# A change to a kernel

A Trainium2 kernel in raw Bass. Each change is traced through the code before it is run; then its result is given, and at the end why.

## The inputs

From the reference program:

~~~python
D_MODEL = 1024
BATCH = 1
SEQ = 1024
DEPTH = 2
GRID_W = 64
CTX_LEN = 256
N_MIXERS = 3
N_MOD = 6
EPS = 1e-6
F32 = jnp.float32
GLA_HEADS = 4
GLA_DK = D_MODEL // 2
GLA_DV = D_MODEL
GLA_HK = GLA_DK // GLA_HEADS
GLA_HV = GLA_DV // GLA_HEADS
GLA_GATE_RANK = 16
GLA_TAU = 16.0
GLA_CHUNK = 64
GLA_IN = 2 * GLA_DK + 2 * GLA_DV
MLA_HEADS = 8
MLA_NOPE = 128
MLA_ROPE = 64
MLA_QK = MLA_NOPE + MLA_ROPE
MLA_V = 128
MLA_Q_RANK = 256
MLA_KV_RANK = 128
MLA_IN = MLA_Q_RANK + MLA_KV_RANK + MLA_ROPE
MLA_QBLOCK = 128
ROPE_THETA = 10000.0
SSM_INNER = 2 * D_MODEL
SSM_HEADDIM = 64
SSM_HEADS = SSM_INNER // SSM_HEADDIM
SSM_STATE = 128
SSM_GROUPS = 4
SSM_CONV = 3
SSM_CHUNK = 64
SSM_BC = SSM_GROUPS * SSM_STATE
SSM_XBC = SSM_INNER + 2 * SSM_BC
SSM_IN = SSM_INNER + SSM_XBC + 2 * SSM_HEADS
FFN_HIDDEN = 2816
FFN_CONV = 3
N_GLA = len(range(0, DEPTH, N_MIXERS))
N_MLA = len(range(1, DEPTH, N_MIXERS))
N_SSM = len(range(2, DEPTH, N_MIXERS))
~~~

The reference program's inputs, by name, type and shape:

~~~text
x: float32 [1, 1024, 1024]
c: float32 [1, 1024]
ctx: float32 [1, 256, 1024]
c_ctx: float32 [1024]
ada_w: float32 [2, 1024, 6144]
ada_b: float32 [2, 6144]
norm_mix_w: float32 [2, 1024]
norm_ffn_w: float32 [2, 1024]
ffn_w_up: float32 [2, 1024, 5632]
ffn_conv_w: float32 [2, 3, 5632]
ffn_conv_b: float32 [2, 5632]
ffn_w_down: float32 [2, 2816, 1024]
gla_w_in: float32 [1, 1024, 3072]
gla_w_g1: float32 [1, 2, 1024, 16]
gla_w_g2: float32 [1, 2, 16, 512]
gla_b_g: float32 [1, 2, 512]
gla_norm_w: float32 [1, 256]
gla_w_out: float32 [1, 1024, 1024]
mla_w_in: float32 [1, 1024, 448]
mla_q_a_norm: float32 [1, 256]
mla_w_uq: float32 [1, 256, 1536]
mla_kv_a_norm: float32 [1, 128]
mla_w_ukv: float32 [1, 128, 2048]
mla_q_norm: float32 [1, 192]
mla_k_norm: float32 [1, 192]
mla_w_out: float32 [1, 1024, 1024]
ssm_w_in: float32 [0, 1024, 5184]
ssm_conv_w: float32 [0, 3, 3072]
ssm_conv_b: float32 [0, 3072]
ssm_dt_bias: float32 [0, 2, 32]
ssm_a_log: float32 [0, 2, 32]
ssm_d: float32 [0, 32]
ssm_norm_w: float32 [0, 2048]
ssm_w_out: float32 [0, 2048, 1024]
~~~

## The kernel

This version passes the check below. Parts that the changes do not touch are left out, as marked.

~~~python
from contextlib import ExitStack, contextmanager
import numpy as np
import concourse.bass as bass
from concourse import mybir
F32 = mybir.dt.float32
F32R = mybir.dt.float32r
ACT = mybir.ActivationFunctionType
ALU = mybir.AluOpType
AX = mybir.AxisListType
P = 128
D = 1024
KD = D // P
CTX, SEQ = 256, 1024
T = CTX + SEQ
NT = T // P
EPS = 1e-6
BANK = 512
KB = 1024
GH, GDK, GDV = 4, 128, 256
# ... lines 20 to 27 stand in the diff
FH = 2816
FT = FH // P
ALL = ((0, 256), (256, 512), (768, 512))
LATENT = ((CTX, 512), (CTX + 512, 512))
BOTH_SEQ = ((0, CTX, 1), (CTX, T, 0))
LATENT_SEQ = ((CTX, T, 0),)
def lead(groups):
# ... lines 35 to 37 left out
class Chip:
    def __init__(self, nc, ctx):
# ... lines 40 to 42 left out
        self.psf = self.ps[:, :, :].rearrange("p b n -> p (b n)")
        self.total = self.at("squares_total", 218, [P, T])
    def at(self, name, kb, shape, dt=F32):
        self.n += 1
        return self.nc.alloc_sbuf_tensor_at(f"{name}_{self.n}", shape, dt, offset=int(kb * KB))
# ... lines 48 to 60 left out
def modulation(c, cT_d, adaw_d, adab_d, normw_d, ones_d, x, x_d, total):
# ... lines 62 to 67 left out
    c.q_scale = c.at("q_scale", 20.5, [P, 2 * GH])
# ... lines 69 to 77 left out
    small, cond_ready, rows, row_copied, turned, mod_ready, eps_set = c.sems(
        "small", "cond_ready", "rows", "row_copied", "turned", "mod_ready", "eps_set")
# ... lines 80 to 84 left out
    with c.stage() as block:
# ... lines 86 to 95 left out
        def _(act):
# ... lines 97 to 99 left out
            act.activation(cond_hi[:, :, :], act_cond[:, :, :], ACT.Copy).then_inc(cond_set, 1)
            def high(i, s):
                act.wait_ge(w_in[s], (i + 1) * 16)
                act.wait_ge(rows, i * R + s + 1)
                for k in (0, HALF):
                    act.activation(w_hi[:, s, k:k + HALF, :], w[:, s, k:k + HALF, :], ACT.Copy
                                   ).then_inc(w_hi_set, 1)
            def copy(i, s):
                act.wait_ge(rows, i * R + s + R + 1)
                act.activation(row[:, s, :], c.ps[0:2, s, :], ACT.Copy).then_inc(row_copied, 1)
# ... lines 110 to 121 left out
        def _(pool):
# ... lines 123 to 125 left out
            for k in range(KD):
                for t, m in ALL:
                    pool.wait_ge(summed, n + 1)
                    pool.tensor_tensor(sq[:, 0:m], x[:, k, t:t + m], x[:, k, t:t + m], ALU.mult
                                       ).then_inc(squared, 1)
                    pool.wait_ge(squared, n + 1)
                    pool.tensor_tensor(total[:, t:t + m], total[:, t:t + m], sq[:, 0:m], ALU.add
# ... lines 133 to 135 left out
        def _(pe):
# ... lines 137 to 148 left out
            def turn(i, s):
# ... lines 150 to 154 left out
                mm.then_inc(turned, 1)
# ... lines 156 to 165 left out
        def _(dve):
            dve.memset(c.eps[:, :], EPS).then_inc(eps_set, 1)
            dve.memset(c.q_scale[:, 0:GH], GDK ** -0.5).then_inc(eps_set, 1)
            dve.memset(c.q_scale[:, GH:2 * GH], 1.0).then_inc(eps_set, 1)
# ... lines 170 to 181 left out
            def add_bias(i, s):
                n = i * R + s
                dve.wait_ge(turned, i * R + s + 1)
                dve.tensor_tensor(
# ... lines 186 to 188 left out
                    ALU.add).then_inc(mod_ready, 1)
# ... lines 190 to 199 left out
def normalise(c, block, layer, which, x, h_hi, h_lo, kb, first, seqs, total=None):
# ... lines 201 to 217 left out
    def _(act):
# ... lines 219 to 229 left out
        for k in range(KD):
# ... lines 231 to 238 left out
            act.activation(h_hi[:, k, span], full[:, k % 2, span], ACT.Copy).then_inc(hi_set, 1)
    @block.vector
    def _(dve):
        dve.scalar_tensor_tensor(gain[:, :, :], c.mod[:, base + 8:base + 16, :], 1.0,
                                 c.normw[:, 2 * layer + which, :].unsqueeze(2).broadcast_to([P, KD, 2]),
                                 ALU.add, ALU.mult).then_inc(gain_set, 1)
        for k in range(KD if summing else 0):
# ... lines 246 to 248 left out
            else:
                dve.wait_ge(added, k)
                dve.tensor_tensor(total[:, span], total[:, span], wide[:, k % 2, span],
                                  ALU.add).then_inc(added, 1)
        def scale(k):
            if k >= 2:
                dve.wait_ge(shifted, len(seqs) * (k - 1))
            dve.tensor_tensor(wide[:, k % 2, span], x[:, k, span], rstd[:, span],
                              ALU.mult).then_inc(scaled, 1)
# ... lines 258 to 274 left out
def project(c, block, w_d, tiles, kt, x_hi, x_lo, groups, kb, evacuate, on="scalar", beside=None,
# ... lines 276 to 295 left out
    def _(pool):
        pool.sem_inc(split, 2)
        with pool.Fori(0, tiles // 2, 1) as i:
            for s in range(2):
# ... lines 300 to 302 left out
                pool.tensor_scalar(w_hi[:, s, :, :], raw[:, s, :, :], 1.0, 1.0, ALU.mult,
                                   ALU.mult).then_inc(hi_set, 1)
# ... lines 305 to 372 left out
    def _(eng):
        eng.sem_inc(read, 2)
        def tile(i, s):
            eng.wait_ge(done, i * 2 + s + 3)
            if beside is not None and on == "vector":
                eng.wait_ge(copied[s], (i + 1) * 16)
            evacuate(eng, i * 2 + s, c.psf[:, 3 * s * BANK + pad:3 * s * BANK + pad + n]).then_inc(read, 1)
        if squares is None:
            with eng.Fori(0, tiles // 2, 1) as i:
                for s in range(2):
                    tile(i, s)
        else:
            _, sq, total = squares
            def add(m, slot):
                eng.wait_ge(squared, m + 1)
                eng.wait_ge(summed, m + 2)
                eng.tensor_tensor(total[:, span], total[:, span], sq[:, slot, span], ALU.add
                                  ).then_inc(summed, 1)
            eng.sem_inc(summed, 1)
            eng.memset(total[:, span], 0.0).then_inc(summed, 1)
            tile(0, 0)
            with eng.Fori(0, tiles // 2 - 1, 1) as i:
                tile(i, 1)
                add(i * 2, 0)
                tile(i + 1, 0)
                add(i * 2 + 1, 1)
            tile(tiles // 2 - 1, 1)
            add(tiles - 2, 0)
            add(tiles - 1, 1)
# ... lines 402 to 404 left out
def gla_low_rank(c, block, wg1_d, h_hi, h_lo, g1, kb, psum_read):
# ... lines 406 to 415 left out
    def _(pool):
        pool.memset(g1[:, :], 1.0).then_inc(ones_set, 1)
        pool.wait_ge(w_in, 16)
        pool.tensor_scalar(w_hi[:, :, :], raw[:, :, :], 1.0, 1.0, ALU.mult, ALU.mult).then_inc(hi_set, 1)
# ... lines 420 to 423 left out
    def _(pe):
        pe.wait_ge(split, 1)
        pe.wait_ge(*psum_read)
        for t, m in ALL:
            for k in range(KD):
                for a, b in split_passes(w_hi, w_lo, h_hi, h_lo):
                    mm = pe.matmul(c.psf[0:64, pad + t:pad + t + m], a[:, k, :], b[:, k, t:t + m],
# ... lines 431 to 434 left out
    def _(act):
        act.wait_ge(done, 1)
        act.wait_ge(ones_set, 1)
        for q in (0, 32):
            act.activation(g1[q:q + RANK, :], c.psf[q:q + RANK, pad:pad + T], ACT.Copy).then_inc(read, 1)
def gla_values(c, wvr_d, vr_d, h_hi, h_lo):
# ... lines 441 to 449 left out
    with c.stage() as block:
# ... lines 451 to 457 left out
        def _(pool):
            pool.sem_inc(split, 2)
            with pool.Fori(0, tiles // 2, 1) as i:
                for s in range(2):
# ... lines 462 to 464 left out
                    pool.tensor_scalar(w_hi[:, s, :, :], raw[:, s, :, :], 1.0, 1.0, ALU.mult,
                                       ALU.mult).then_inc(hi_set, 1)
# ... lines 467 to 485 left out
        def _(act):
# ... lines 487 to 489 left out
            def evacuate(i, function):
                for u in range(2 * NT):
# ... lines 492 to 496 left out
                    act.dma_start(vr_d[u % NT, :, bass.ds((i * 2 + u // NT) * W, W)],
                                  out[:, q, :]).then_inc(stored[q], 16)
            with act.Fori(0, tiles // 4, 1) as i:
                evacuate(i, ACT.Copy)
            with act.Fori(tiles // 4, tiles // 2, 1) as i:
                evacuate(i, ACT.Silu)
            for q in range(RING):
# ... lines 504 to 512 stand in the diff
    att = c.at("att", 179, [P, 2, P])
    kt = c.at("k_turned", 180, [P, 2, P])
    x = c.at("gate", 181, [P, GH * GDK])
    u1 = c.at("gate_log", 183, [P, GH * GDK])
# ... lines 517 to 545 stand in the diff
    with c.stage() as block:
        @block.sync
        def _(sp):
            for dst, src in ((tree_raw[:, :], tree_d), (mask[:, :, :], mask_d), (w2[:, :], w2_d)):
                sp.dma_start(dst, src).then_inc(small, 16)
            sp.dma_start(v[:, :, :], vr_d[:, :, 0:D].rearrange("t p n -> p t n")).then_inc(v_in, 16)
        @block.gpsimd
        def _(pool):
            pool.wait_ge(small, 48)
            pool.tensor_scalar(tree[:, :, :], tree_raw[:, :].rearrange("p (a b) -> p a b", a=2), 1.0, 1.0,
                               ALU.mult, ALU.mult).then_inc(tree_set, 1)
            pool.wait_ge(tree_set, 1)
            def body(pool, s, chunk, nxt, prev):
                for u in range(U):
                    d, h = divmod(u, GH)
                    pool.wait_ge(e_set, s * U + (u + 1))
# ... lines 562 to 570 stand in the diff
            pe.sem_inc(turned, 2)
            pe.sem_inc(tree_done, 2)
            pe.sem_inc(o_done, 2)
            pe.sem_inc(ks_done, 2)
            pe.wait_ge(tree_set, 1)
            pe.wait_ge(v_in, 16)
            pe.wait_ge(s_set, U)
            def gate(s, d):
                q = 32 * d
                pe.wait_ge(g1_copied, s * 2 + (d + 1))
                pe.matmul(c.psf[:, GATE_PS:GATE_PS + BANK], g1s[q:q + RANK + 1, :],
                          w2[q:q + RANK + 1, :], start=True, stop=True).then_inc(gate_done, 1)
            def decay(s, u):
                d, h = divmod(u, GH)
                pe.wait_ge(lg_split, s * 2 + (d + 1))
                pe.wait_ge(e_set, s * U + u)
                for n, a in enumerate((lg_hi, lg_lo)):
                    for t in range(0, NBLK * P, BANK):
                        m = min(BANK, NBLK * P - t)
                        mm = pe.matmul(c.psf[:, E_PS + t:E_PS + t + m], a[:, d, h * P:(h + 1) * P],
                                       tree[:, d, t:t + m], start=(n == 0), stop=(n == 1))
                mm.then_inc(e_done, 1)
            def products(s, u, chunk):
# ... lines 594 to 600 stand in the diff
                              start=True, stop=True)
                pe.matmul(c.psf[:, TREE_PS + DIAG * P:TREE_PS + (DIAG + 1) * P],
                          kd[u % 2][:, DIAG * P:(DIAG + 1) * P], qk[:, h, bass.ds(chunk[d] * P, P)],
# ... lines 604 to 610 stand in the diff
                pe.wait_ge(o_added, s * U + (u + 1))
                pe.wait_ge(s_set, s * U + (u + U))
                pe.wait_ge(qs_set, s * U + (u + 1))
                pe.matmul(c.psf[:, O_PS:O_PS + GDV], qs[:, u % 2, :], state[:, u, :],
                          start=True, stop=False)
                pe.wait_ge(att_set, s * U + (u + 1))
                vc = v[:, bass.ds(chunk[d], 1), h * GDV:(h + 1) * GDV]
                pe.matmul(c.psf[:, O_PS:O_PS + GDV], att[:, u % 2, :], vc, start=False,
                          stop=True).then_inc(o_done, 1)
                pe.wait_ge(kt_set, s * U + (u + 1))
                pe.matmul(c.psf[:, KS_PS:KS_PS + GDV], kt[:, u % 2, :], vc, start=True,
                          stop=True).then_inc(ks_done, 1)
# ... lines 623 to 627 left out
            def body(pe, s, chunk, nxt, prev):
                for u in range(U):
                    products(s, u, chunk)
                    if u + 2 < U:
                        decay(s, u + 2)
                    elif nxt:
                        decay(s + 1, u + 2 - U)
                    if nxt and u in (2, 6):
                        pe.wait_ge(kt_set, s * U + (u + 1))
                        gate(s + 1, u // 4)
                    if u:
                        output(s, u - 1, chunk)
                    elif prev:
                        output(s + (-1), U - 1, prev)
            steps(pe, body)
            output(NT - 1, U - 1, (NT - 1, 2))
# ... lines 644 to 649 stand in the diff
                    act.wait_ge(gate_done, d if begins(s) else s * 2 + d - 1)
                act.activation(g1s[q:q + 32, :], g1[q:q + 32, bass.ds(chunk[d] * P, P)], ACT.Copy
                               ).then_inc(g1_copied, 1)
            def gate_copy(s, d):
                act.wait_ge(gate_done, s * 2 + (d + 1))
                act.wait_ge(lg_set, s * 2 + d)
                act.activation(x[:, :], c.psf[:, GATE_PS:GATE_PS + BANK], ACT.Copy).then_inc(gate_read, 1)
# ... lines 657 to 660 left out
                act.activation(u1[:, :], u1[:, :], ACT.Ln, bias=1.0).then_inc(log_set, 1)
            def gate_high(s, d):
                act.wait_ge(lg_set, s * 2 + (d + 1))
                if not begins(s):
                    act.wait_ge(e_done, s * U + (d * GH - GH))
                act.activation(lg_hi[:, d, :], lg[:, :], ACT.Copy).then_inc(lgh_set, 1)
            def decay(s, u):
# ... lines 668 to 675 stand in the diff
            gate_input(0, 1, (0, 1))
            for d in range(2):
                gate_copy(0, d)
                gate_log(0, d)
                gate_high(0, d)
            decay(0, 0)
            decay(0, 1)
            def body(act, s, chunk, nxt, prev):
                for u in range(U):
                    act.wait_ge(turned, s * U + (u + 3))
# ... lines 686 to 691 stand in the diff
                        decay(s + 1, u + 2 - U)
                    if nxt and u in (1, 5):
                        gate_input(s + 1, u // 4, nxt)
                    if nxt and u in (2, 6):
                        gate_copy(s + 1, u // 4)
                    if nxt and u in (3, 7):
                        gate_log(s + 1, u // 4)
                    if nxt and u == 4:
                        gate_high(s + 1, 0)
                    if prev and u == 0:
                        gate_high(s, 1)
            steps(act, body)
# ... lines 704 to 709 stand in the diff
            def gate_negative(s, d):
                dve.wait_ge(gate_read, s * 2 + (d + 1))
                dve.wait_ge(lg_set, s * 2 + d)
                dve.scalar_tensor_tensor(u1[:, :], x[:, :], -1.0, x[:, :], ALU.mult, ALU.min
                                         ).then_inc(neg_set, 1)
            def gate_sum(s, d):
                dve.wait_ge(log_set, s * 2 + (d + 1))
                dve.wait_ge(lgh_set, s * 2 + d)
                dve.wait_ge(lg_split, s * 2 + d)
                dve.scalar_tensor_tensor(lg[:, :], x[:, :], 0.0, u1[:, :], ALU.min, ALU.subtract
                                         ).then_inc(lg_set, 1)
            def gate_low(s, d):
                dve.wait_ge(lgh_set, s * 2 + (d + 1))
                dve.tensor_tensor(lg_lo[:, d, :], lg[:, :], lg_hi[:, d, :].bitcast(F32),
                                  ALU.subtract).then_inc(lg_split, 1)
            def query(s, u, chunk):
                d, h = divmod(u, GH)
                qc = qk[:, h, bass.ds(chunk[d] * P, P)]
                dve.wait_ge(e_set, s * U + (u + 1))
                dve.wait_ge(tree_done, s * U + (u + 1))
                dve.tensor_tensor(
# ... lines 731 to 754 stand in the diff
                dve.wait_ge(o_done, s * U + (u + 3))
                dve.wait_ge(o_added, s * U + 1)
                dve.tensor_tensor(oc, c.psf[:, O_PS:O_PS + GDV].unsqueeze(1), oc, ALU.add
                                  ).then_inc(o_added, 1)
                dve.wait_ge(ks_done, s * U + (u + 3))
                dve.wait_ge(s_set, s * U + U)
                dve.wait_ge(fade_set, s * U + (u + 1))
                dve.scalar_tensor_tensor(state[:, u, :], state[:, u, :], fade[:, u % 4:u % 4 + 1],
                                         c.psf[:, KS_PS:KS_PS + GDV], ALU.mult, ALU.add
                                         ).then_inc(s_set, 1)
            for d in range(2):
# ... lines 766 to 773 stand in the diff
                        query(s, u + 1, chunk)
# ... lines 775 to 788 stand in the diff
                        gate_sum(s + 1, u // 4)
                    if nxt and u == 4:
# ... lines 791 to 797 stand in the diff
    gnorm = c.at("gnorm", 141, [P, GDV])
    ms = c.at("mean_square", 142, [P, 2, GH])
    rs = c.at("o_rstd", 142.25, [P, 2, GH])
    junk = c.at("squares", 143, [P, GH, GDV])
    r = c.at("r", 147, [P, 2, D])
    y = c.at("y", 155, [P, 2, D])
    small, squared, logged, rs_set, normed, gated, turned, hi_set, lo_set = c.sems(
        "small", "squared", "logged", "rs_set", "normed", "gated", "y_turned", "y_hi_set", "y_lo_set")
    r_in = [c.sem(f"r_in{s}") for s in range(2)]
    def tiles(eng, ahead, behind):
        ahead(0, 0)
        with eng.Fori(0, NT // 2 - 1, 1) as i:
# ... lines 810 to 817 left out
    def _(sp):
        sp.dma_start(gnorm[:, :], gnorm_d.broadcast_to([P, GDV])).then_inc(small, 16)
    @block.scalar
    def _(act):
        act.preload_act_table_set("natural_log_exp_and_others")
        act.sem_inc(squared, GH)
        def sums(i, s):
# ... lines 825 to 827 left out
            for h in range(GH):
                act.wait_ge(squared, t * GH + (h + 1))
                act.activation(junk[:, h, :].unsqueeze(1), o[:, bass.ds(t, 1), h * GDV:(h + 1) * GDV],
                               ACT.Square, accum_out=ms[:, s, h:h + 1]).then_inc(squared, 1)
            act.wait_ge(squared, t * GH + 2 * GH)
            act.wait_ge(normed, t * GH + GH)
# ... lines 834 to 837 left out
        def high(i, s):
            t = i * 2 + s
            for half in range(2):
                act.wait_ge(turned, t * 2 + (half + 5))
                act.activation(y_hi[:, 4 * half:4 * half + 4, bass.ds(t * P, P)],
                               c.ps[:, 6 + half, :].rearrange("p (k t) -> p k t", t=P),
                               ACT.Copy).then_inc(hi_set, 1)
        tiles(act, sums, high)
    @block.vector
    def _(dve):
        dve.sem_inc(gated, 2)
        dve.sem_inc(lo_set, 2)
        dve.sem_inc(normed, 2 * GH)
        dve.wait_ge(small, 16)
        def norm(i, s):
            t = i * 2 + s
            dve.wait_ge(turned, t * 2 + 2)
            dve.wait_ge(rs_set, t + 1)
            for h in range(GH):
                w = slice(h * GDV, (h + 1) * GDV)
                dve.scalar_tensor_tensor(y[:, s, w].unsqueeze(1), o[:, bass.ds(t, 1), w],
                                         rs[:, s, h:h + 1], gnorm[:, :].unsqueeze(1), ALU.mult, ALU.mult
                                         ).then_inc(normed, 1)
            dve.wait_ge(r_in[s], (i + 1) * 16)
            dve.wait_ge(normed, t * GH + 3 * GH)
            dve.tensor_tensor(y[:, s, :], y[:, s, :], r[:, s, :], ALU.mult).then_inc(gated, 1)
        def low(i, s):
            t = i * 2 + s
            for half in range(2):
                at = slice(4 * half, 4 * half + 4)
                dve.wait_ge(hi_set, t * 2 + (half + 1))
                dve.tensor_tensor(y_lo[:, at, bass.ds(t * P, P)],
                                  c.ps[:, 6 + half, :].rearrange("p (k t) -> p k t", t=P),
                                  y_hi[:, at, bass.ds(t * P, P)].bitcast(F32), ALU.subtract
                                  ).then_inc(lo_set, 1)
        tiles(dve, norm, low)
    def turn(pe, t):
        if t == 0:
            pe.sem_inc(turned, 4)
        pe.wait_ge(gated, t + 3)
        for half in range(2):
# ... lines 879 to 882 left out
            mm.then_inc(turned, 1)
    return turn, lo_set, 2
def ffn(c, block, layer, h_hi, h_lo, resid, groups, seqs, wup_d, conv_d, wdn_d, out_d, ready):
# ... lines 886 to 914 left out
    def u(half):
        return c.psf[:, 3 * half * BANK + pad:3 * half * BANK + pad + n]
    def tiles(eng, body):
        body(eng, 0, 0, False)
        body(eng, 1, 1, True)
        with eng.Fori(1, FT // 2, 1) as i:
# ... lines 921 to 937 left out
    def _(pool):
        pool.sem_inc(up_split, 2)
        pool.sem_inc(dn_split, 1)
        with pool.Fori(0, FT // 2, 1) as i:
            for s in range(2):
                f = i * 2 + s
                for half in range(2):
# ... lines 945 to 947 left out
                    pool.tensor_scalar(up_hi[:, half, :, :], up_raw[:, half, :, :], 1.0, 1.0,
                                       ALU.mult, ALU.mult).then_inc(up_hi_set, 1)
# ... lines 950 to 962 left out
    def _(pe):
# ... lines 964 to 988 left out
        def body(pe, f, s, with_down):
            if not with_down:
                return first_tile()
            step, j = 0, 0
            for half in range(2):
                pe.wait_ge(up_split, f * 2 + (half + 3))
                pe.wait_ge(u_read, f * 2 + (half + 1))
                at = 3 * half * BANK + pad
                for t, w in groups:
                    for k in range(KD):
                        mm = up(half, k, at, t, w)
                        if t == groups[-1][0] and k == KD - 1:
                            mm.then_inc(up_done, 1)
                        while j < ND and place[j] == step:
                            if j == 0:
                                pe.wait_ge(lo_set, f + 1)
                                pe.wait_ge(dn_split, f + 1)
                            down(f - 1, 1 - s, j)
                            j += 1
                        step += 1
                    at += w
# ... lines 1010 to 1015 left out
    def _(act):
        act.wait_ge(small, 16)
        def centre(f, half):
            act.wait_ge(up_done, f * 2 + (half + 3))
            act.activation(y[:, half, span], u(half), ACT.Identity,
                           scale=cw[:, bass.ds(f * 8 + (half * 4 + 1), 1)],
                           bias=cw[:, bass.ds(f * 8 + (half * 4 + 3), 1)]).then_inc(centred, 1)
        with act.Fori(0, FT // 2, 1) as i:
            for s in range(2):
# ... lines 1025 to 1032 left out
                act.activation(act_hi[:, s, span], y[:, 0, span], ACT.Copy).then_inc(hi_set, 1)
    @block.vector
    def _(dve):
# ... lines 1036 to 1057 left out
        def add(f, j):
# ... lines 1059 to 1066 left out
        def body(dve, f, s, with_down):
            if with_down:
                for j in range(in_gate):
                    add(f - 1, j)
            dve.wait_ge(lo_set, f + 1)
            convolve(f, 0)
            if with_down:
                for j in range(in_gate, ND):
                    add(f - 1, j)
            convolve(f, 1)
            dve.wait_ge(silu_set, f + 1)
            dve.wait_ge(u_read, f * 2 + 4)
            if len(seqs) > 1:
                dve.wait_ge(tap0, f * 2 + 2)
            dve.tensor_tensor(y[:, 0, span], y[:, 0, span], y[:, 1, span], ALU.mult).then_inc(mult_set, 1)
            dve.wait_ge(hi_set, f + 1)
            dve.tensor_tensor(act_lo[:, s, span], y[:, 0, span], act_hi[:, s, span].bitcast(F32),
                              ALU.subtract).then_inc(lo_set, 1)
# ... lines 1085 to 1095 left out
def gla_layer(c, a, x0):
    h_hi = c.at("h0_hi", 101, [P, KD, T], F32R)
    h_lo = c.at("h0_lo", 141, [P, KD, T], F32R)
    qk = c.at("qk", 21, [P, 2 * GH, T])
# ... lines 1100 to 1119 left out
def add_projection(c, block, w_d, y_hi, y_lo, resid, groups, seqs, layer, kb, load, total, ready=None,
# ... lines 1121 to 1124 left out
    def evacuate(dve, m, ps):
        for a, b, j in seqs:
            r = resid[:, bass.ds(m, 1), a:b]
            last = dve.scalar_tensor_tensor(
                r, ps[:, a - first:b - first].unsqueeze(1),
                c.mod[:, bass.ds(m + (layer * 48 + 2 * KD), 1), j:j + 1], r, ALU.mult, ALU.add)
            if b < T:
                last.then_inc(added, 1)
        return last
    project(c, block, w_d, KD, KD, y_hi, y_lo, groups, kb, evacuate, on="vector", beside=load,
            squares=(resid, sq, total), ready=ready, tokens=tokens)
# ... lines 1136 to 1144 left out
def mla_latents(c, a, raw, cq_hi, cq_lo, ckv, ckv_hi, ckv_lo, k_pe, pe_sq, rope, norms, half):
# ... lines 1146 to 1159 left out
    with c.stage() as block:
# ... lines 1161 to 1167 left out
        def _(act):
# ... lines 1169 to 1178 left out
            act.activation(pe_sq[:, :], c.psf[:, A:A + T], ACT.Copy).then_inc(copied, 1)
            act.wait_ge(folded, 1)
            act.activation(k_pe[:, :], c.psf[:, B:B + T], ACT.Copy).then_inc(copied, 1)
# ... lines 1182 to 1201 left out
        def _(dve):
# ... lines 1203 to 1206 left out
            for j in range(2):
                dve.scalar_tensor_tensor(full[:, j, lat], raw[:, j, lat], qa[:, j:j + 1], rstd[:, 0, lat],
                                         ALU.mult, ALU.mult).then_inc(full_set, 1)
# ... lines 1210 to 1220 left out
        def _(pool):
            for j in range(3):
                pool.wait_ge(full_set, j + 1)
                dst, src = (cq_hi[:, j, :], full[:, j, lat]) if j < 2 else (ckv_hi[:, :], ckv[:, :])
                pool.tensor_scalar(dst, src, 1.0, 1.0, ALU.mult, ALU.mult).then_inc(hi_set, 1)
# ... lines 1226 to 1233 left out
def attention(c, a, cq_hi, cq_lo, ckv, ckv_hi, ckv_lo, k_pe, pe_sq, rope, norms, o2):
# ... lines 1235 to 1267 left out
    (s_done, max_set, neg_set, p_set, inv_set, normed, turned, pth_set, ptl_set, pv_done, o_set) = c.sems(
# ... lines 1269 to 1287 left out
    with c.stage() as block:
# ... lines 1289 to 1298 left out
        def _(pool):
            with pool.Fori(0, MH // 2, 1) as i:
                for slot in range(2):
# ... lines 1302 to 1322 left out
                    pool.tensor_tensor(kp[:, :], k_pe[:, :], rstd[:, :], ALU.mult).then_inc(kp_set, 1)
# ... lines 1324 to 1331 left out
                    for part in range(2):
                        pool.wait_ge(dve_read, h * NV + (5 + 2 * part))
                        pool.nop(nofuse=True)
                        pool.tensor_scalar(q_hi[:, 1, part * BANK:(part + 1) * BANK], q_turn[:, :], 1.0, 1.0,
                                           ALU.mult, ALU.mult).then_inc(q_pe_hi_set, 1)
                        pool.wait_ge(q_sq_set, h * 4 + (2 * part + 2))
                        pool.tensor_tensor(q_sq[0:ROPE, 0, :], q_sq[0:ROPE, 0, :], q_sq[0:ROPE, 1, :],
                                           ALU.add).then_inc(q_added, 1)
        @block.tensor
        def _(pe):
# ... lines 1342 to 1399 left out
            def turn_p(h, t, n):
# ... lines 1401 to 1407 left out
                mm.then_inc(turned, 1)
# ... lines 1409 to 1419 left out
            def body(h, slot, follows):
                for t in range(QT):
                    for g in range(NU):
                        unit = t * NU + g
                        if g == 0 and t % 2 == 0:
                            if t:
                                values(h, t // 2 - 1)
                            elif not begins(h):
                                values(h - 1, PAIRS - 1)
                        turn_p(h, t, g)
                        if unit in V_UNITS:
                            piece(h, "v", V_UNITS.index(unit), slot)
                        if follows:
                            for step, part in PREPARE.get(unit, ()):
                                if (step, part) in PIECES:
                                    piece(h + 1, step, part, 1 - slot)
                        if t + 2 < QT:
                            scores(h, t + 2, g, slot)
                        elif follows:
                            scores(h + 1, t + 2 - QT, g, 1 - slot)
                if not follows:
                    values(h, PAIRS - 1)
# ... lines 1442 to 1450 left out
        def _(act):
            act.preload_act_table_set("natural_log_exp_and_others")
            act.sem_inc(o_set, 1)
            def prepare(h, step, part):
# ... lines 1455 to 1457 left out
                if step == "k":
# ... lines 1459 to 1461 left out
                    act.activation(kf[:, t:t + m], work[:, 0:m], ACT.Copy).then_inc(act_read, 1)
# ... lines 1463 to 1469 left out
                elif step == "q":
                    act.activation(q_sq[:, 0, :], work, ACT.Square).then_inc(q_sq_set, 1)
                    act.activation(q_hi[:, 0, half], work, ACT.Copy).then_inc(q_hi_set, 1)
# ... lines 1473 to 1481 left out
            def exponential(h, t):
                act.wait_ge(neg_set, h * QT + (t + 1))
                if t >= 2 or not begins(h):
                    act.wait_ge(turned, h * (QT * NU) + (t - 1) * NU)
# ... lines 1486 to 1488 left out
            def out(h, pair):
                act.wait_ge(pv_done, h * PAIRS + (pair + 1))
                act.activation(o2[:, bass.ds(h, 1), pair * 2 * P:(pair + 1) * 2 * P],
                               c.psf[:, O_PS:O_PS + 2 * P].unsqueeze(1), ACT.Copy).then_inc(o_set, 1)
            def body(h, slot, follows):
                for t in range(QT):
                    for n, (k0, w) in enumerate(UNITS):
                        unit = t * NU + n
                        act.wait_ge(turned, h * (QT * NU) + (t * NU + n + 1))
                        if t % 2 == 0 and n == 0:
                            if t:
                                out(h, t // 2 - 1)
                            elif not begins(h):
                                out(h - 1, PAIRS - 1)
                        act.activation(pt_hi[:, k0:k0 + w, t % 2 * P:t % 2 * P + P],
                                       c.psf[:, T_PS:T_PS + w * P].rearrange("p (k t) -> p k t", t=P),
                                       ACT.Copy).then_inc(pth_set, 1)
                        if n == 0:
                            if t + 1 < QT:
                                exponential(h, t + 1)
                            elif follows:
                                exponential(h + 1, 0)
                        if unit in V_UNITS:
                            part = V_UNITS.index(unit)
                            k0, w = UNITS[part]
                            act.wait_ge(piece_done, h * NP + (number("v", part) + 1))
                            act.activation(v_hi[:, k0:k0 + w, :],
                                           work[:, 0:w * P].rearrange("p (k t) -> p k t", t=P), ACT.Copy
                                           ).then_inc(v_hi_set, 1)
                        if follows:
                            for step, part in PREPARE.get(unit, ()):
                                prepare(h + 1, step, part)
                if not follows:
                    out(h, PAIRS - 1)
# ... lines 1523 to 1529 left out
        def _(dve):
# ... lines 1531 to 1533 left out
            dve.tensor_tensor(k_weight[:, :], norms[:, 0:1], norms[:, 2:3], ALU.mult).then_inc(consts_set, 1)
            def prepare(h, step, part, slot):
# ... lines 1536 to 1547 left out
                elif step == "k_low":
# ... lines 1549 to 1552 left out
                elif step == "q":
# ... lines 1554 to 1556 left out
                elif step == "q_pe":
# ... lines 1558 to 1560 left out
                    dve.scalar_tensor_tensor(q_turn[:, :], work, norms[:, 1:2],
                                             rope[:, CTX + part * BANK:CTX + (part + 1) * BANK],
                                             ALU.mult, ALU.mult).then_inc(dve_read, 1)
                elif step == "q_pe_low":
# ... lines 1565 to 1567 left out
            def largest(h, t):
                dve.wait_ge(s_done, h * QT + (t + 1))
                dve.tensor_reduce(stats[:, MAX, t:t + 1], c.psf[:, S_PS[t % 2]:S_PS[t % 2] + T], AX.X,
# ... lines 1571 to 1574 left out
                dve.tensor_scalar(stats[:, NEG, t:t + 1], stats[:, MAX, t:t + 1], -1.0,
                                  stats[:, QR, t:t + 1], ALU.mult, ALU.mult).then_inc(neg_set, 1)
            def normal(h, t):
# ... lines 1578 to 1580 left out
                dve.tensor_scalar(p[:, t % 2, :], p[:, t % 2, :], stats[:, INV, t:t + 1], None, ALU.mult
                                  ).then_inc(normed, 1)
            def body(h, slot, follows):
                for t in range(QT):
                    for n, (k0, w) in enumerate(UNITS):
                        unit = t * NU + n
                        at = slice(t % 2 * P, t % 2 * P + P)
                        if n == 0:
                            if t + 1 < QT:
                                largest(h, t + 1)
                            elif follows:
                                largest(h + 1, 0)
                        dve.wait_ge(pth_set, h * (QT * NU) + (t * NU + n + 1))
                        dve.tensor_tensor(pt_lo[:, k0:k0 + w, at],
                                          c.psf[:, T_PS:T_PS + w * P].rearrange("p (k t) -> p k t", t=P),
                                          pt_hi[:, k0:k0 + w, at].bitcast(F32), ALU.subtract
                                          ).then_inc(ptl_set, 1)
                        if unit in V_UNITS:
                            part = V_UNITS.index(unit)
                            k1, w1 = UNITS[part]
                            dve.wait_ge(v_hi_set, h * NU + (part + 1))
                            dve.tensor_tensor(v_lo[:, k1:k1 + w1, :],
                                              work[:, 0:w1 * P].rearrange("p (k t) -> p k t", t=P),
                                              v_hi[:, k1:k1 + w1, :].bitcast(F32), ALU.subtract
                                              ).then_inc(dve_read, 1)
                        if n == 1:
                            if t + 1 < QT:
                                normal(h, t + 1)
                            elif follows:
                                normal(h + 1, 0)
                        if follows:
                            for step, part in PREPARE.get(unit, ()):
                                prepare(h + 1, step, part, 1 - slot)
            for steps in PREPARE.values():
                for step, part in steps:
# ... lines 1616 to 1618 left out
            heads(dve, body)
def mla_layer(c, a, resid):
# ... lines 1621 to 1623 left out
    def keep(act, m, ps):
        return act.activation(raw[:, bass.ds(m, 1), :], ps.unsqueeze(1), ACT.Copy)
# ... lines 1626 to 1648 left out
def split_outputs(c, block, o2, y_hi, y_lo):
    hi_set, lo_set = c.sems("y_hi_set", "y_lo_set")
    @block.scalar
    def _(act):
        for k in range(MH):
            act.activation(y_hi[:, k, CTX:T], o2[:, k, :], ACT.Copy).then_inc(hi_set, 1)
# ... lines 1655 to 1663 left out
        c = Chip(nc, ctx)
        x0 = c.at("x0", 21, [P, KD, T])
        modulation(c, a["cT"], a["adaw"], a["adab"], a["normw"], a["eye"], x0, a["xT"], c.total)
        resid = gla_layer(c, a, x0)
        ffn_layer(c, a, 0, resid, 0)
        mla_layer(c, a, resid)
        ffn_layer(c, a, 1, resid, CTX, out)
# ... lines 1671 to 1677 stand in the diff
        low, high = np.minimum(t, middle), np.maximum(t, middle)
        tree[0, :, level, :] = (t[:, None] > low) & (t[:, None] <= high)
        mask[0, :, level, :] = ((t[:, None] // size == t[None] // size)
                                & (t[:, None] <= middle[:, None]) & (t[None] > middle[None]))
    mask[0, :, DIAG, :] = np.eye(P)
    tree[0, :, CUM, :] = t[:, None] <= t[None]
    tree[0, :, REST, :] = t[:, None] > t[None]
    tree[1] = tree[0][::-1, :, ::-1]
    mask[1] = mask[0][::-1, :, ::-1]
    return (np.ascontiguousarray(tree.transpose(1, 0, 2, 3).reshape(P, -1)),
            np.ascontiguousarray(mask.transpose(1, 0, 2, 3).reshape(P, 2, -1)))
def rope_table():
    n = ROPE // 4
    inv = np.float32(10000.0) ** (-np.arange(n, dtype=np.float32) / np.float32(n))
    at = np.arange(SEQ)
    ang = np.concatenate([(at // 64)[:, None].astype(np.float32) * inv,
                          (at % 64)[:, None].astype(np.float32) * inv], axis=1)
    cos, sin = np.cos(ang).T, np.sin(ang).T
    table = np.zeros((P, T), np.float32)
    table[:ROPE, :CTX] = 1.0
    table[:ROPE, CTX:] = np.concatenate([cos, cos])
    table[ROPE:, CTX:] = np.concatenate([-sin, sin])
    return table
def tiles_of(w, width):
    k, m = w.shape
    return np.ascontiguousarray(w.reshape(k // P, P, m // width, width).transpose(2, 1, 0, 3))
def columns(v):
    return np.ascontiguousarray(v.reshape(-1, P).T)
def swapped(a):
    h = a.shape[-1] // 2
    return np.concatenate([a, a[..., h:], a[..., :h]], axis=-1)
def lay_out(i):
    i = {k: np.asarray(v) for k, v in i.items()}
    tokens = np.concatenate([i["ctx"][0], i["x"][0]])
    a = {}
    a["xT"] = np.ascontiguousarray(tokens.reshape(T, KD, P).transpose(2, 1, 0))
    a["cT"] = np.ascontiguousarray(np.stack([i["c"][0], i["c_ctx"]]).reshape(2, KD, P).transpose(2, 1, 0))
    a["adaw"] = np.concatenate([tiles_of(i["ada_w"][n], BANK) for n in range(2)])
    a["adab"] = columns(i["ada_b"].reshape(-1))
    norms = np.stack([i["norm_mix_w"][0], i["norm_ffn_w"][0], i["norm_mix_w"][1], i["norm_ffn_w"][1]])
    a["normw"] = np.ascontiguousarray(norms.reshape(4, KD, P).transpose(2, 0, 1))
    half = np.zeros((P, P), np.float32)
    half[:ROPE] = 1.0
    fold = np.tile(np.eye(ROPE, dtype=np.float32), (2, 2))
    a["eye"] = np.stack([np.ones((P, P), np.float32), np.eye(P, dtype=np.float32), half, fold])
    w = i["gla_w_in"][0]
    dk = GH * GDK
    a["wqk"] = tiles_of(w[:, :2 * dk], P)
    a["wvr"] = tiles_of(w[:, 2 * dk:], 256)
    g1 = np.zeros((D, 64), np.float32)
    w2 = np.zeros((64, dk), np.float32)
# ... lines 1729 to 1734 left out
    a["tree"], a["mask"] = tree_constants()
    a["gnorm"] = i["gla_norm_w"].reshape(1, GDV)
    a["wgo"] = tiles_of(i["gla_w_out"][0], P)
    for n in range(2):
        up = i["ffn_w_up"][n].reshape(D, 2, FT, P).transpose(0, 2, 1, 3).reshape(D, -1)
        a[f"up{n}"] = tiles_of(up, P)
        taps = np.concatenate([i["ffn_conv_w"][n], i["ffn_conv_b"][n][None]])
        a[f"conv{n}"] = np.ascontiguousarray(
# ... lines 1743 to 1745 left out
    a["win"] = tiles_of(np.concatenate([w[:, :-ROPE], swapped(w[:, -ROPE:])], axis=1), P)
# ... lines 1747 to 1749 left out
    w = np.concatenate([w[..., :NOPE], swapped(w[..., NOPE:])], axis=-1)
    a["wuq"] = tiles_of(w.reshape(Q_RANK, -1), 2 * P)
    a["wukv"] = np.ascontiguousarray(i["mla_w_ukv"][0].reshape(P, MH, 2 * P).transpose(1, 0, 2))
    for n, k in (("qn", "mla_q_norm"), ("kn", "mla_k_norm")):
        v = i[k][0]
        a[n] = columns(np.concatenate([v[:NOPE], swapped(v[NOPE:])]))
# ... lines 1756 to 1758 left out
def kernel(**inputs):
# ... lines 1760 to 1771 left out
    return np.ascontiguousarray(y.transpose(2, 1, 0)).reshape(1, SEQ, D)
~~~

## The check

Each version is built for the chip and then run in the instruction-level simulator with its race detector on. The run must end, and the outputs must be finite and agree with the reference within bounds. A version can fail by a data race, a semaphore race, a deadlock, NaN or inf, wrong values, a read of memory that it has not written, or a refusal by the build. The simulator fills memory that was never written with NaN and refuses most reads of bytes that still belong to an earlier tile.

## Change 1, to the kernel above

~~~diff
--- before.py
+++ after.py
@@ -20,8 +20,8 @@
 RANK = 16
 TAU = 16.0
 LEVELS = 7
-DIAG, CUM, REST = LEVELS, LEVELS + 1, LEVELS + 2
-NBLK = LEVELS + 3
+DIAG, REST, CUM = LEVELS, LEVELS + 1, LEVELS + 2
+NPAIR, NKEY, NBLK = LEVELS + 1, LEVELS + 2, LEVELS + 3
 MH, NOPE, ROPE = 8, 128, 64
 QK_W = NOPE + ROPE
 Q_RANK = 256
@@ -504,9 +504,10 @@
                 act.wait_ge(stored[q], (2 * NT // RING * (tiles // 2) + 1) * 16)
 def gla_scan(c, qk, v, o, g1, tree_d, mask_d, w2_d, vr_d):
     nc, U = c.nc, 2 * GH
-    LB = CUM * P
+    LB = NPAIR * P
     tree = c.at("tree", 141, [P, 2, NBLK * P], F32R)
-    mask = c.at("mask", 151, [P, 2, LB])
+    mask = c.at("mask", 151, [P, 2, (NPAIR) * P])
+    chosen = c.at("chosen", 204, [P, 2, 2, P])
     state = c.at("state", 159, [P, U, GDV])
     e = c.at("decay", 167, [P, 2, NBLK * P])
     w2 = c.at("w2", 177, [64, GH * GDK])
@@ -517,29 +518,35 @@
     lg = c.at("lg", 185, [P, GH * GDK])
     lg_hi = c.at("lg_hi", 187, [P, 2, GH * GDK], F32R)
     lg_lo = c.at("lg_lo", 191, [P, 2, GH * GDK], F32R)
-    qd = c.at("q_decayed", 195, [P, 2, LB])
+    qd = c.at("q_decayed", 195, [P, 2, LEVELS * P])
     qs = c.at("q_for_state", 203, [P, 2, P])
-    masked = c.at("masked", 204, [P, LB])
-    kd = [c.at("k_decayed0", 208, [P, NBLK * P]), c.at("k_decayed1", 218, [P, NBLK * P])]
+    kd = [c.at("k_decayed0", 208, [P, NKEY * P]), c.at("k_decayed1", 218, [P, NKEY * P])]
     g1s = c.at("g1_chunk", 19.25, [64, P])
     fade = c.at("fade", 19.75, [P, 4])
     tree_raw = c.at("tree_raw", 195, [P, 2 * NBLK * P])
     (small, v_in, tree_set, g1_copied, gate_done, gate_read, neg_set, exp_set, log_set, lg_set, lgh_set,
-     lg_split, e_done, e_set, q_set, qs_set, fade_set, k_set, tree_done, turned, kt_set, masked_set, att_set,
+     lg_split, e_done, e_set, q_set, qs_set, fade_set, k_set, tree_done, turned, kt_set, cleared, picked, att_set,
      o_done, o_added, ks_done, s_set) = c.sems(
         "small", "v_in", "tree_set", "g1_copied", "gate_done", "gate_read", "neg_set", "exp_set",
         "log_set", "lg_set", "lgh_set", "lg_split", "e_done", "e_set", "q_set", "qs_set", "fade_set", "k_set",
-        "tree_done", "turned", "kt_set", "masked_set", "att_set", "o_done", "o_added", "ks_done", "s_set")
+        "tree_done", "turned", "kt_set", "cleared", "picked",
+        "att_set", "o_done", "o_added", "ks_done", "s_set")
+    PICKS = (NPAIR) // 2
     E_PS, TREE_PS, O_PS, KS_PS, GATE_PS = 0, 3 * BANK, 5 * BANK, 6 * BANK, 7 * BANK
     def begins(s):
         return isinstance(s, int) and s == 0
     def ends(s):
         return isinstance(s, int) and s == NT - 1
-    def steps(eng, body):
+    def steps(eng, body, unrolled=False):
         L = NT - 1
         body(eng, 0, (0, 1), (1, 0), None)
         body(eng, 1, (1, 0), (2, L), (0, 1))
         body(eng, 2, (2, L), (3, L - 1), (1, 0))
+        if unrolled:
+            for i in range(3, L):
+                body(eng, i, (i, L + 2 - i), (i + 1, L + 1 - i), (i - 1, L + 3 - i))
+            body(eng, L, (L, 2), None, (L - 1, 3))
+            return
         with eng.Fori(3, L, 1) as i:
             body(eng, i, (i, i * -1 + (L + 2)), (i + 1, i * -1 + (L + 1)), (i + (-1), i * -1 + (L + 3)))
         body(eng, L, (L, 2), None, (L - 1, 3))
@@ -562,9 +569,12 @@
                     pool.wait_ge(turned, s * U + (u + 1))
                     pool.tensor_tensor(
                         kd[u % 2][:, :].rearrange("p (b t) -> p b t", t=P),
-                        e[:, u % 2, :].rearrange("p (b t) -> p b t", t=P),
-                        qk[:, GH + h, bass.ds(chunk[d] * P, P)].unsqueeze(1).broadcast_to([P, NBLK, P]),
+                        e[:, u % 2, 0:NKEY * P].rearrange("p (b t) -> p b t", t=P),
+                        qk[:, GH + h, bass.ds(chunk[d] * P, P)].unsqueeze(1).broadcast_to([P, NKEY, P]),
                         ALU.mult).then_inc(k_set, 1)
+                    pool.wait_ge(o_done, s * U + (u + 1))
+                    pool.tensor_tensor(qs[:, u % 2, :], e[:, u % 2, CUM * P:NBLK * P],
+                                       qk[:, h, bass.ds(chunk[d] * P, P)], ALU.mult).then_inc(qs_set, 1)
             steps(pool, body)
         @block.tensor
         def _(pe):
@@ -594,7 +604,7 @@
                 d, h = divmod(u, GH)
                 pe.wait_ge(q_set, s * U + (u + 1))
                 pe.wait_ge(k_set, s * U + (u + 1))
-                pe.wait_ge(masked_set, s * U + u)
+                pe.wait_ge(picked, (s * U + u) * PICKS)
                 for b in range(LEVELS):
                     pe.matmul(c.psf[:, TREE_PS + b * P:TREE_PS + (b + 1) * P],
                               kd[u % 2][:, b * P:(b + 1) * P], qd[:, u % 2, b * P:(b + 1) * P],
@@ -604,7 +614,7 @@
                           start=True, stop=True).then_inc(tree_done, 1)
                 pe.wait_ge(kt_set, s * U + u)
                 pe.wait_ge(gate_read, NT * 2 if ends(s) else s * 2 + (2 + (u > 2) + (u > 6)))
-                pe.transpose(c.psf[:, GATE_PS:GATE_PS + P], kd[u % 2][:, REST * P:NBLK * P],
+                pe.transpose(c.psf[:, GATE_PS:GATE_PS + P], kd[u % 2][:, REST * P:NKEY * P],
                              c.ident[:, :]).then_inc(turned, 1)
             def output(s, u, chunk):
                 d, h = divmod(u, GH)
@@ -644,6 +654,12 @@
         @block.scalar
         def _(act):
             act.preload_act_table_set("natural_log_exp_and_others")
+            def fading(s, u):
+                last = CUM * P + (P - 1 if u // GH == 0 else 0)
+                act.wait_ge(e_set, s * U + (u + 1))
+                act.wait_ge(s_set, s * U + (u + U - 3))
+                act.activation(fade[:, u % 4:u % 4 + 1], e[:, u % 2, last:last + 1], ACT.Copy
+                               ).then_inc(fade_set, 1)
             def gate_input(s, d, chunk):
                 q = 32 * d
                 if d or not begins(s):
@@ -668,8 +684,9 @@
                 act.wait_ge(e_done, s * U + (u + 1))
                 if not begins(s) or u >= 2:
                     act.wait_ge(qs_set, s * U + (u - 1))
+                    act.wait_ge(q_set, s * U + (u - 1))
+                    act.wait_ge(k_set, s * U + (u - 1))
                     act.wait_ge(fade_set, s * U + (u - 1))
-                    act.wait_ge(k_set, s * U + (u - 1))
                 act.activation(e[:, u % 2, :], c.psf[:, E_PS:E_PS + NBLK * P], ACT.Exp,
                                scale=1.0 / TAU).then_inc(e_set, 1)
             gate_input(0, 0, (0, 1))
@@ -686,6 +703,7 @@
                     act.wait_ge(ks_done, s * U + (u + 1))
                     act.activation(kt[:, u % 2, :], c.psf[:, GATE_PS:GATE_PS + P], ACT.Copy
                                    ).then_inc(kt_set, 1)
+                    fading(s, u)
                     if u + 2 < U:
                         decay(s, u + 2)
                     elif nxt:
@@ -704,6 +722,7 @@
         @block.vector
         def _(dve):
             dve.memset(o[:, :, :], 0.0).then_inc(o_added, 1)
+            dve.memset(chosen[:, :, :, :], 0.0).then_inc(cleared, 1)
             for u in range(U):
                 dve.memset(state[:, u, :], 0.0).then_inc(s_set, 1)
             dve.wait_ge(tree_set, 1)
@@ -731,24 +750,24 @@
                     qd[:, u % 2, 0:LEVELS * P].rearrange("p (b t) -> p b t", t=P),
                     e[:, u % 2, 0:LEVELS * P].rearrange("p (b t) -> p b t", t=P),
                     qc.unsqueeze(1).broadcast_to([P, LEVELS, P]), ALU.mult).then_inc(q_set, 1)
-            def query_state(s, u, chunk):
-                d, h = divmod(u, GH)
-                last = CUM * P + (P - 1 if d == 0 else 0)
-                dve.wait_ge(o_done, s * U + (u + 1))
-                dve.tensor_tensor(qs[:, u % 2, :], e[:, u % 2, CUM * P:REST * P],
-                                  qk[:, h, bass.ds(chunk[d] * P, P)], ALU.mult).then_inc(qs_set, 1)
-                dve.wait_ge(s_set, s * U + (u + U - 3))
-                dve.tensor_copy(fade[:, u % 4:u % 4 + 1], e[:, u % 2, last:last + 1]).then_inc(fade_set, 1)
             def attention(s, u):
                 d = u // GH
                 dve.wait_ge(tree_done, s * U + (u + 3))
                 dve.wait_ge(att_set, s * U + u)
-                dve.tensor_tensor(masked[:, :], c.psf[:, TREE_PS:TREE_PS + LB], mask[:, d, :],
-                                  ALU.mult).then_inc(masked_set, 1)
-                dve.wait_ge(masked_set, s * U + (u + 1))
+                for n in range(PICKS):
+                    if n:
+                        dve.wait_ge(picked, (s * U + u) * PICKS + n)
+                    at = (2 * n) * P
+                    dve.copy_predicated(
+                        chosen[:, d, :, :].rearrange("p b t -> p (b t)"),
+                        mask[:, d, 2 * n * P:2 * (n + 1) * P].bitcast(mybir.dt.int32),
+                        c.psf[:, TREE_PS + at:TREE_PS + at + 2 * P]).then_inc(picked, 1)
+            def attention_sum(s, u):
+                d = u // GH
+                dve.wait_ge(picked, (s * U + u) * PICKS + PICKS)
                 dve.wait_ge(o_done, s * U + (u + 1))
-                dve.tensor_reduce(att[:, u % 2, :], masked[:, :].rearrange("p (b t) -> p t b", t=P),
-                                  AX.X, ALU.add).then_inc(att_set, 1)
+                dve.tensor_tensor(att[:, u % 2, :], chosen[:, d, 0, :], chosen[:, d, 1, :], ALU.add
+                                  ).then_inc(att_set, 1)
             def update(s, u, chunk):
                 d, h = divmod(u, GH)
                 oc = o[:, bass.ds(chunk[d], 1), h * GDV:(h + 1) * GDV]
@@ -766,8 +785,8 @@
                 gate_negative(0, d)
                 gate_sum(0, d)
                 gate_low(0, d)
+            dve.wait_ge(cleared, 1)
             query(0, 0, (0, 1))
-            query_state(0, 0, (0, 1))
             def body(dve, s, chunk, nxt, prev):
                 for u in range(U):
                     if u + 1 < U:
@@ -775,14 +794,11 @@
                     elif nxt:
                         query(s + 1, 0, nxt)
                     attention(s, u)
+                    attention_sum(s, u)
                     if u:
                         update(s, u - 1, chunk)
                     elif prev:
                         update(s + (-1), U - 1, prev)
-                    if u + 1 < U:
-                        query_state(s, u + 1, chunk)
-                    elif nxt:
-                        query_state(s + 1, 0, nxt)
                     if nxt and u in (2, 6):
                         gate_negative(s + 1, u // 4)
                     if nxt and u in (3, 7):
@@ -791,7 +807,7 @@
                         gate_low(s + 1, 0)
                     if prev and u == 0:
                         gate_low(s, 1)
-            steps(dve, body)
+            steps(dve, body, unrolled=True)
             update(NT - 1, U - 1, (NT - 1, 2))
 def gla_finish(c, block, o, y_hi, y_lo, gnorm_d, vr_d):
     nc = c.nc
@@ -1671,7 +1687,7 @@
 def tree_constants():
     t = np.arange(P)
     tree = np.zeros((2, P, NBLK, P), np.float32)
-    mask = np.zeros((2, P, CUM, P), np.float32)
+    mask = np.zeros((2, P, NPAIR, P), np.float32)
     for level in range(LEVELS):
         size = P >> level
         middle = t // size * size + size // 2 - 1
~~~

### Trace

1. Hunks in order.
- Constants: CUM and REST swap, giving DIAG=7, REST=8, CUM=9; new NPAIR=8, NKEY=9, NBLK=10.
- Buffers: `chosen` appears at 204 KB, `masked` goes, `qd` drops to 7 blocks and `kd` to 9.
- Semaphores: `masked_set` becomes `cleared` and `picked`; PICKS=4; `steps` gains an unrolled form.
- Pool: key product over 9 blocks, plus the `qs` product.
- PE: `products` waits on `picked`; the transpose slice becomes `REST*P:NKEY*P`.
- ACT: `fading` added; the waits of `decay` gain `q_set`.
- DVE: memset of `chosen`, four `copy_predicated`, `attention_sum`; `query_state` removed; steps unrolled.
- Host: mask has NPAIR levels.

2. Block order. The host writes `tree[..., CUM, :]` and `tree[..., REST, :]` by name, so they follow the swap. Exp covers all 10 blocks of `e`. The key product takes blocks 0..8, which are levels, DIAG and REST. The transpose reads `8*128:9*128`, which is REST. `qs` reads `e` at `9*128:10*128`, which is CUM. The old mask had CUM=8 levels and NPAIR is 8, so its shape is unchanged. This closes.

3. SBUF extents in KB. `tree` is 2*10*128*4 = 10240 B, 141..151. `mask` is 2*8*128*4 = 8192 B, 151..159. `qd` is 2*7*128*4 = 7168 B, 195..202. `qs` is 1024 B, 203..204. `chosen` is 2*2*128*4 = 2048 B, 204..206. `kd` is 4608 B each, 208..212.5 and 218..222.5. `tree_raw` is `[P, 2*NBLK*P]` at 195: 2560*4 = 10240 B, so 195..205. It shares 204..205 with `chosen`, as well as bytes with `qd` and `qs`. Whether these overlaps are separated in time is step 4's question.

4. Who touches 204..205 first? SP issues `sp.dma_start(dst, src).then_inc(small, 16)` for `tree_raw[:, :]` at the start of the stage. Pool then does `pool.wait_ge(small, 48)` and reads all of `tree_raw` into `tree`, incrementing `tree_set`. `qd` is written by `query`, after `dve.wait_ge(tree_set, 1)`. `qs` is written by Pool after its own `pool.wait_ge(tree_set, 1)`. Those two overlaps close.
The DVE stream opens thus: `dve.memset(o...)`, `dve.memset(chosen[:, :, :, :], 0.0).then_inc(cleared, 1)`, eight state memsets, and only then `dve.wait_ge(tree_set, 1)`. The `chosen` memset has no wait before it in the stage. SP does not wait on `cleared`, and Pool does not either; the only wait on `cleared` is DVE's own, before `query(0, 0, ...)`. So the memset writes bytes 204..205 while the DMA writes the same bytes and Pool reads them, with no order in either direction.
The last 1 KB of `tree_raw` is flat columns 2304..2559, which are direction 1, blocks 8 and 9. If the DMA lands after the memset, chosen direction 0 holds raw tree ones and zeros; if the memset lands between DMA and Pool's read, REST and CUM of direction 1 become zero. The Trainium skill's architecture overview says engines run in parallel and that unsynchronised access to the same memory is a real hazard; the semaphore is the only order. Previously `masked`, at the same 204 KB, was written only after `tree_done`, so the overlap was harmless.

5. Could the stage's opening order the two? A barrier at stage entry precedes both accesses and leaves them unordered relative to each other. The memset of `o` in front of it delays it by some time but is no wait. The pair stays unordered.

6. `picked` arithmetic. Each unit adds 4. DVE for unit 0: n=0 has no picked wait, n=1..3 wait for 1..3, and the sum waits for 4. PE's unit 1 waits `(0+1)*4` = 4, and a middle unit s=5, u=3 waits 43*4 = 172, all picks of the 43 earlier units. Does the next unit's first pick overwrite `chosen` before the sum has read it? `attention` waits `att_set >= s*U+u`, which is the previous sum. Closed.

7. Values of `chosen`. The picks put blocks 2n and 2n+1 into slots 0 and 1. For a fixed direction the masks repeat each chunk and each causal pair belongs to one level, so every nonzero position is rewritten and the others keep the zero. PSUM columns 3*512..3*512+1024 are banks 3 and 4. Each pick has one PSUM data input, with its mask in SBUF; mask bits of 1.0 as int32 are nonzero. The value logic closes given a clean memset.

8. `qs` on Pool. All operands are SBUF, so the bar on PSUM for Pool does not touch it. Slot u%2 was read by output u-2. `o_done` starts at 2 and reaches v+3 after output v, so `>= u+1` means output u-2 is complete. For u=0 it passes at 1. Could this wait close a cycle? PE issues output u-2 after products u-1, which needs `k_set` for u-1, already issued by Pool. Its `att_set` comes from DVE attention u-2, which waits on nothing newer. No cycle.

9. `fade` on ACT. `fading(s,u)` waits `s_set >= u+U-3`. The eight memsets plus v+1 updates give v+9, so u+5 means update u-4 is complete, the last reader of slot u%4. Update u waits `fade_set` u+1. `decay(s,u+2)` waits for `qs_set`, `q_set`, `k_set` and `fade_set` at u+1, covering the four readers of `e` slot u%2. For u=0 they ask for 1. Pool's second item needs only output -2, satisfied by the start value. Closed.

10. Unrolled steps on DVE. For i=3..8 with L=9 the chunk is `(i, 11-i)`; i=3 gives (3, 8), the next (4, 7), the previous (2, 9), matching `i*-1+(L+2)`. The last body is (9, 2) with previous (8, 3). Semaphore values become integers equal to those the loops produce on the other engines. Correct.

11. Weighing. Counters, slots and block indices hold. The remaining fault is the `chosen` memset against the `tree_raw` DMA and Pool's read at 204..205 KB. It is unordered on every schedule and occurs at the opening of the scan stage, before any product is computed. A race detector should report it before wrong values could be compared, so a data race is the forecast.

Verdict before the run: it fails with a data race (chance of passing: 4 in 100).

### Result

The version failed with a data race.

~~~text
RaceCondition: Single-core race (core 0)
WRITE(chosen_94_2521) without proper synchronization with prior op WRITE(tree_raw_111_2538) that updates small_112 to 16, but this WRITE only waited on small_112 >= 0 since its last clear or decrement (89 increments before that are not counted). The prior op is SDMA packets on HWDGE queue of SP (qSPDynamicHW) engines 0,1,2,3,4,5,6,7,8,9,10,11,12,13,14,15 (#46 on engine 0).
Prior Instruction I-2542 :  SP DMACopy out=[dt.float32@tree_raw_111_2538_set:[[2560, 128], [1, 2560]]] in=[dt.float32@in_tree_set:[[2560, 128], [1, 2560]]] queue=qSPDynamicHW mode=Copy oob_is_err=True cce_op=AluOpType.bypass single_packet=False ant_dge_precooked=True  update:S[small_112]+=16
Current Instruction I-4971 : DVE Memset out=[dt.float32@chosen_94_2521_set:[[512, 128], [1, 512]]] mode=Const constant=0  update:S[cleared_133]++1
~~~

## Trying a fix

Step 4 found this: the message's `chosen` memset (I-4971) runs with no wait on `small`, against SP's `tree_raw` DMA at 204 to 205 KB. The memset needs the order that `dve.wait_ge(tree_set, 1)` already supplies after both the DMA and Pool's read; `o` and `state` lie elsewhere.

~~~diff
--- before.py
+++ after.py
@@ -723,8 +723,8 @@
         def _(dve):
             dve.memset(o[:, :, :], 0.0).then_inc(o_added, 1)
-            dve.memset(chosen[:, :, :, :], 0.0).then_inc(cleared, 1)
             for u in range(U):
                 dve.memset(state[:, u, :], 0.0).then_inc(s_set, 1)
             dve.wait_ge(tree_set, 1)
+            dve.memset(chosen[:, :, :, :], 0.0).then_inc(cleared, 1)
             def gate_negative(s, d):
                 dve.wait_ge(gate_read, s * 2 + (d + 1))
~~~

Pool waits for `small` at 48 and raises `tree_set` when its read of `tree_raw` is complete, so the moved memset follows both accesses. `cleared` still reaches 1 before the wait that guards the picks, and Pool needs nothing from the memset to raise `tree_set`, so no cycle arises. No byte or count changes. The remaining risk is a fault in the picks or in `qs` on Pool that the early stop hid; their counts close. Chance of passing: 88 in 100.

The patched version passed the check.

The pass confirms that the wait on `tree_set`, now ahead of the `chosen` memset, closes the race; the patched version was not run on a chip. The patch cures the fault. It gives up the memset's overlap with the load and Pool's copy. Placing `chosen` at 206 KB, 206 to 208, is another place to mend, not run. That `o` lies elsewhere rests on a left-out line.

## Why change 1 failed

Two accesses to shared bytes, at least one of them a write, need an order from a semaphore wait or a barrier when one is a DMA's and the other that of an engine that did not issue it, or when two engines make them; the code's layout gives the sharing. Before the change `tree_done`, which follows `tree_set`, protected `masked`.

A chip could be harmed: the Trainium skill's architecture page calls unsynchronised access a real hazard. A late DMA leaves tree values in `chosen`; a memset that lands between the DMA and Pool's copy zeroes REST and CUM of direction 1. Neither was run on a chip.

The trace in hindsight. The forecast was right. Step 4 decided it, on the extents of step 3, which recount correctly: 10240 B for `tree_raw` and 2048 B for `chosen`.

Step 5's "A barrier at stage entry precedes both accesses" rests on the left-out body of `stage`. The message confirms that nothing orders the pair, which is all the verdict needed.

The patched version keeps the `picked`, `qs`, `fade` and unrolled-step code. Its pass supports steps 6 to 10 in the simulator. The trace named no separate second fault, and none showed; Pool's read in step 4 belongs to the same overlap and is ordered by the same wait.

To carry over. When a change puts a buffer that is cleared at stage start where a later-written buffer stood, compute its byte range against staging buffers loaded at that start and, where they overlap, check that the clear is ordered after their DMA and last reader.
